# A change to a kernel

A Trainium2 kernel in Tile for eight cores. Each change is traced through the code before it is run; then its result is given, and at the end why.

## The inputs

From the reference program:

~~~python
D_MODEL = 1024
BATCH = 1
SEQ = 256
DEPTH = 2
CHUNK = 64
Q_BLOCK = 128
D_FF = 2816
NORM_EPS = 1e-6
A_HEADS = 4
A_QK_DIM = 64
A_V_DIM = 2 * A_QK_DIM
A_WIDTH = A_HEADS * A_V_DIM
A_COLS = 3 * A_WIDTH
B_HEAD_DIM = 64
B_WIDTH = D_MODEL - A_WIDTH
B_HEADS = B_WIDTH // B_HEAD_DIM
B_DECAY_RANK = 64
B_A_RANK = 64
B_GATE_RANK = 128
B_VRES_RANK = 32
B_LN_EPS = 64e-5
B_COLS = 3 * B_WIDTH + B_DECAY_RANK + B_A_RANK + B_GATE_RANK
B_SPLITS = [B_WIDTH, 2 * B_WIDTH, 3 * B_WIDTH, 3 * B_WIDTH + B_DECAY_RANK,
            3 * B_WIDTH + B_DECAY_RANK + B_A_RANK]
EVEN_IN = A_COLS + B_COLS
C_HEADS = 4
C_QK_DIM = D_MODEL // C_HEADS
C_V_DIM = 2 * C_QK_DIM
C_QK_WIDTH = C_HEADS * C_QK_DIM
C_V_WIDTH = C_HEADS * C_V_DIM
ODD_IN = 2 * C_QK_WIDTH + 2 * C_V_WIDTH
N_EVEN = (DEPTH + 1) // 2
N_ODD = DEPTH // 2
kernel_name = 'hybrid_diffattn_rwkv7_retention_macaron'
~~~

The reference program's inputs, by name, type and shape, before any split over the cores:

~~~text
x: bfloat16 [1, 256, 1024]
norms: bfloat16 [2, 6, 1024]
ffn_wgu: bfloat16 [2, 2, 1024, 5632]
ffn_wd: bfloat16 [2, 2, 2816, 1024]
even_w_in: bfloat16 [1, 1024, 3328]
even_w_out: bfloat16 [1, 1024, 1024]
diff_lam: bfloat16 [1, 4, 64]
diff_subln: bfloat16 [1, 128]
rwkv_mu: bfloat16 [1, 1792]
rwkv_vec: bfloat16 [1, 7, 512]
rwkv_w_up: bfloat16 [1, 64, 512]
rwkv_a_up: bfloat16 [1, 64, 512]
rwkv_g_up: bfloat16 [1, 128, 512]
rwkv_v0: bfloat16 [0, 512]
rwkv_v_down: bfloat16 [0, 512, 32]
rwkv_v_up: bfloat16 [0, 32, 512]
odd_w_in: bfloat16 [1, 1024, 6144]
odd_w_out: bfloat16 [1, 2048, 1024]
~~~

## The kernel

This version passes the check below. Parts that the changes do not touch are left out, as marked.

~~~python
import math
import numpy as np
import ml_dtypes
import concourse.bass as bass
import concourse.tile as tile
from concourse import mybir
BF = mybir.dt.bfloat16
F32 = mybir.dt.float32
I32 = mybir.dt.int32
A = mybir.AluOpType
AF = mybir.ActivationFunctionType
NR = 8
SEQ = 256
D = 1024
T = 128
KT = 8
FF = 352
FSZ = (128, 128, 96)
EXPH = math.exp(-0.5)
def input_shard_spec():
    ax = ("core_a", "core_b", "hbm")
    return {
        "ffn_wd": (None, None, ax, None),
        "odd_w_out": (None, ax, None),
        "rwkv_w_up": (None, None, ax),
        "rwkv_a_up": (None, None, ax),
        "rwkv_g_up": (None, None, ax),
        "rwkv_vec": (None, None, ax),
    }
def _shared_consts():
    p = np.arange(128)
    ident = np.eye(128, dtype=np.float32)
    ones = np.full((128, 128), 1.0 / 1024, np.float32)
    blk64 = (p[:, None] // 64 == p[None, :] // 64).astype(np.float32)
    cent = ident - blk64 / 64
    strict_u = (p[:, None] < p[None, :]).astype(np.float32)
    incl_u = (p[:, None] <= p[None, :]).astype(np.float32)
    strict_l = strict_u.T
    blk16 = (p[:, None] // 16 == p[None, :] // 16).astype(np.float32)
    parts = [ident, ones, cent, strict_u, incl_u, ones * 2, strict_u * blk16, strict_l * blk16]
    parts += [strict_l * (1 - blk16), blk64, blk64 / 64]
    return np.concatenate(parts, axis=1).astype(ml_dtypes.bfloat16)
def _core_consts():
    out = np.zeros((NR, 128, 256), np.float32)
    sb = np.zeros((NR, 128, 384), np.float32)
    i = np.arange(SEQ, dtype=np.float64)
    dist = np.abs(i[:, None] - i[None, :])
    allowed = (i[None, :] // 64) <= (i[:, None] // 64)
    for c in range(NR):
        h = c // 2
        slope = 2.0 ** (-8.0 / 4 * (h + 1))
        bias = np.where(allowed, -slope * dist, -1.0e30)
        sb[c, :, 0:128] = bias[0:128, 0:128]
        sb[c, :, 128:384] = bias[128:256, :]
        g = 1.0 - 2.0 ** (-5.0 - h)
        dm = np.where(allowed, np.exp(math.log(g) * dist), 0.0) / 16.0
        out[c, :, 0:128] = dm[0:128, 0:128].T
        out[c, :, 128:256] = dm[128:256, 0:128].T
    return out, sb.astype(ml_dtypes.bfloat16)
FILL = 0.5
MANUAL = {mybir.EngineType.PE}
MANUAL3 = {mybir.EngineType.PE, mybir.EngineType.Activation, mybir.EngineType.DVE}
class Conductor:
    def __init__(self, filler):
        self.streams, self.events, self.pe, self.filler = [], {}, 0.0, filler
    def add(self, gen, ready):
        self.streams.append([gen, ready, None])
    def run(self):
        while self.streams:
            best = None
            for s in self.streams:
                if s[2] is not None:
                    if s[2] not in self.events:
                        continue
                    s[1] = max(s[1], self.events[s[2]])
                    s[2] = None
                key = (max(s[1], self.pe), s[1])
                if best is None or key < best[0]:
                    best = (key, s)
            s = best[1]
            try:
                r = next(s[0])
            except StopIteration:
                self.streams.remove(s)
                continue
            if r[0] == "stop":
                self.events.setdefault("stopped", []).append(s)
                self.streams.remove(s)
            elif r[0] == "wait":
                s[2] = r[1]
            elif r[0] == "set":
                self.events[r[1]] = s[1] + r[2]
            elif r[0] == "spawn":
                self.add(r[1], s[1])
            else:
                start = max(s[1], self.pe)
                self.filler(start - self.pe)
                self.pe = start + r[0]
                s[1] = self.pe + r[1]
class K:
    def __init__(self, tc, ins, outs):
        self.tc, self.nc, self.ins, self.outs = tc, tc.nc, ins, outs
    def wt(self, H, shape, dt, tag, bufs=1):
        return self.work.tile(shape, dt, tag=f"{tag}{H}", name=f"{tag}{H}", bufs=bufs)
    def pmm(self, H, dt=F32):
        return self.ps.tile([128, 512 if dt is F32 else 1024], dt, tag=f"mm{H}", name=f"mm{H}", bufs=2)
    def pst(self, H, dt=F32):
        return self.ps.tile([128, 512 if dt is F32 else 1024], dt, tag=f"st{H}", name=f"st{H}", bufs=1)
    def pat(self, H, dt=F32):
        return self.ps.tile([128, 512 if dt is F32 else 1024], dt, tag="at", name="at", bufs=1)
    def rsq(self, H, src, parts, n, eps, tag):
        nc = self.nc
        ln = self.wt(H, [128, n], F32, tag + "l")[0:parts, :]
        out = self.wt(H, [128, n], F32, tag + "o")[0:parts, :]
        if eps is None:
            nc.scalar.activation(ln, src, AF.Ln)
        else:
            nc.scalar.activation(ln, src, AF.Ln, bias=eps[0:parts, :])
        nc.scalar.activation(out, ln, AF.Exp, scale=-0.5)
        return out
    def sig_of(self, out, e):
        self.nc.scalar.activation(e, e, AF.Ln, bias=self.one1[0:e.shape[0], :])
        self.nc.scalar.activation(out, e, AF.Exp, scale=-1.0)
    def wdma(self, out, in_):
        i = self.nc.sync.dma_start(out=out, in_=in_)
        if self.paced is not None:
            if len(self.paced) >= 3:
                self.tc.add_manual_dep(
                    i.ins, self.paced[-3].ins.name,
                    mybir.DependencyInfo(mybir.DependencyClass.Sync, mybir.DependencyReason.DATA),
                    reason="pace weight loads")
            self.paced.append(i)
    def load_all(self):
        nc, ins, W, C = self.nc, self.ins, self.wp, self.cp
        shared = nc.inline_tensor(_shared_consts(), name="shared_consts")
        masks, sbias = _core_consts()
        percore = nc.inline_tensor(masks, name="core_consts")
        sbias = nc.inline_tensor(sbias, name="score_bias")
        xa = [self.work.tile([128, D], BF, tag="big", name=f"xin{H}", bufs=4) for H in range(2)]
        sc = C.tile([128, 1408], BF, name="sc")
        nrow = C.tile([96, 128], BF, name="nrow")
        xo = C.tile([32, D], BF, name="xo")
        nc.sync.dma_start(out=xa[0][:], in_=ins["x"][0, 0:128, :])
        nc.scalar.dma_start(out=sc[:, 0:512], in_=shared[:, 0:512])
        nc.scalar.dma_start(out=nrow[:], in_=ins["norms"].rearrange("l i (k p) -> (l i k) p", p=128))
        nc.scalar.dma_start(out=xa[1][:], in_=ins["x"][0, 128:256, :])
        pid = nc.sync.partition_id()
        h = pid // 2
        m = pid % 2
        self.wgu, self.wd = {}, {}
        self.paced = None
        def ffn_gu(l, i, split):
            wg = W.tile([128, KT, 2 * FF], BF, tag="wgu", name=f"wgu{l}{i}", bufs=2)
            src = ins["ffn_wgu"]
            for k0 in range(0, KT, split):
                s = src[l, i, k0 * 128:(k0 + split) * 128, :].rearrange("(k p) (g c) -> p k g c", p=128, g=2)
                for g in range(2):
                    self.wdma(out=wg[:, k0:k0 + split, g * FF:(g + 1) * FF],
                                      in_=s[:, :, g, bass.ds(pid * FF, FF)])
            self.wgu[l, i] = wg
        def ffn_d(l, i):
            wd = W.tile([128, 3, D], BF, tag="wd", name=f"wd{l}{i}", bufs=2)
            s = ins["ffn_wd"]
            for j in range(2):
                self.wdma(out=wd[:, j, :], in_=s[l, i, j * 128:(j + 1) * 128, :])
            self.wdma(out=wd[0:96, 2, :], in_=s[l, i, 256:352, :])
            self.wd[l, i] = wd
        ffn_gu(0, 0, 2)
        for H in range(2):
            self.wdma(out=xo[16 * H:16 * H + 16, :], in_=ins["x"][0, bass.ds(pid * 16 + 128 * H, 16), :])
        ffn_d(0, 0)
        prow = C.tile([32, 128], BF, name="prow")
        nc.gpsimd.memset(prow[:], 0.0)
        mu = ins["rwkv_mu"]
        q = nc.sync
        two = lambda ap, n: ap.unsqueeze(1).to_broadcast([n, 2, 64])
        for i in range(3):
            self.wdma(out=prow[i:i + 1, :].rearrange("o (a c) -> o a c", a=2),
                      in_=two(mu[0:1, bass.ds(512 * i + pid * 64, 64)], 1))
        self.wdma(out=prow[3:5, :], in_=mu[0:1, 1536:1792].rearrange("o (a c) -> (o a) c", a=2))
        self.wdma(out=prow[5:12, :].rearrange("o (a c) -> o a c", a=2), in_=two(ins["rwkv_vec"][0, :, :], 7))
        self.wdma(out=prow[12:13, 0:64], in_=ins["diff_subln"][0:1, bass.ds(m * 64, 64)])
        wup = C.tile([64, 64], BF, name="wup")
        aup = C.tile([128, 64], BF, name="aup")
        gup = C.tile([128, 64], BF, name="gup")
        self.wdma(out=wup[:], in_=ins["rwkv_w_up"][0])
        self.wdma(out=aup[64:128, :], in_=ins["rwkv_a_up"][0])
        self.wdma(out=gup[:], in_=ins["rwkv_g_up"][0])
        self.wup, self.aup, self.gup = wup, aup, gup
        pb = C.tile([128, 384], BF, name="pb")
        self.wdma(out=pb[:], in_=sbias[bass.ds(pid, 1), :, :].rearrange("o p c -> p (o c)"))
        self.sbias = [pb[:, 0:128], pb[:, 128:384]]
        pc = C.tile([128, 256], F32, name="pc")
        self.dmask = [pc[:, 0:128], pc[:, 128:256]]
        lamr = C.tile([1, 256], BF, name="lamr")
        self.wdma(out=lamr[:], in_=ins["diff_lam"][0].rearrange("(o a) b -> o (a b)", o=1))
        self.nrow, self.prow, self.lamr = nrow, prow, lamr
        self.paced = []
        self.wdma(out=sc[:, 512:1408], in_=shared[:, 512:1408])
        self.xin, self.xo, self.sc = xa, xo, sc
        self.ident = sc[:, 0:128]
        self.ones = sc[:, 128:256]
        self.cent = sc[:, 256:384]
        self.su_iu = sc[:, 384:640]
        self.su_sl16 = sc[:, 768:1024]
        self.off16 = sc[:, 1024:1152]
        self.blk64 = sc[:, 1152:1280]
        self.mean64 = sc[:, 1280:1408]
        self.mean512 = sc[:, 640:768]
        we = W.tile([128, KT, 1024], BF, tag="win", name="we")
        src = ins["even_w_in"]
        cols = [(576, None, 256), (448, 2048 + pid * 64, 64), (384, 1536 + pid * 64, 64), (512, 2560 + pid * 64, 64),
                (0, h * 128, 128), (128, 512 + h * 128, 128), (256, 1024 + pid * 64, 64),
                (320, 1024 + h * 128 + (1 - m) * 64, 64)]
        for dst, off, n in cols:
            s = src[0, :, 3072:3328] if off is None else src[0, :, bass.ds(off, n)]
            self.wdma(out=we[:, :, dst:dst + n], in_=s.rearrange("(k p) c -> p k c", p=128))
        self.we = we
        woe = W.tile([128, D], BF, name="woe")
        self.wdma(out=woe[0:64, :], in_=ins["even_w_out"][0, bass.ds(pid * 64, 64), :])
        self.wdma(out=woe[64:128, :], in_=ins["even_w_out"][0, bass.ds(512 + pid * 64, 64), :])
        self.woe = woe
        ffn_gu(0, 1, 2)
        ffn_d(0, 1)
        ffn_gu(1, 0, 2)
        ffn_d(1, 0)
        woo = W.tile([128, 2, D], BF, name="woo")
        self.wdma(out=woo[:], in_=ins["odd_w_out"][0].rearrange("(j p) c -> p j c", p=128))
        self.woo = woo
        self.wdma(out=pc[:], in_=percore[bass.ds(pid, 1), :, :].rearrange("o p c -> p (o c)"))
        wo = W.tile([128, KT, 1024], BF, tag="win", name="wo")
        src = ins["odd_w_in"]
        for dst, off in ((0, h * 256), (256, 1024 + h * 256), (512, 2048 + pid * 256), (768, 4096 + pid * 256)):
            self.wdma(out=wo[:, :, dst:dst + 256],
                              in_=src[0, :, bass.ds(off, 256)].rearrange("(k p) c -> p k c", p=128))
        self.wo = wo
        ffn_gu(1, 1, 2)
        ffn_d(1, 1)
    def prep_small(self):
        nc, C, W = self.nc, self.cp, self.work
        pt = self.pst(0, BF)
        nc.tensor.transpose(pt[:, 0:96], self.nrow[:], self.ident[0:96, 0:96])
        g = C.tile([128, 2, 6, KT], F32, name="g")
        nc.vector.tensor_copy(g[:].rearrange("p l i k -> p (l i k)"), pt[:, 0:96])
        for i in (1, 5):
            nc.vector.tensor_scalar(g[:, :, i, :], g[:, :, i, :], 0.5, None, A.mult)
        self.g = g
    def prep_x(self):
        nc, C = self.nc, self.cp
        ptx = self.pst(1, BF)
        for k in range(KT):
            nc.tensor.transpose(ptx[:, k * 32:(k + 1) * 32], self.xo[:, k * 128:(k + 1) * 128], self.ident[0:32, 0:32])
        self.x, self.x2 = [], []
        for H in range(2):
            x = C.tile([128, KT, 16], F32, name=f"x{H}")
            nc.vector.tensor_copy(x[:], ptx[:, 0:256].rearrange("p (k t) -> p k t", k=KT)[:, :, H * 16:H * 16 + 16])
            self.x.append(x)
            x2 = C.tile([128, KT, 16], BF, name=f"x2{H}")
            nc.scalar.activation(x2[:], x[:], AF.Square)
            self.x2.append(x2)
    def prep_even(self):
        nc, C, W = self.nc, self.cp, self.work
        pt = self.pat(1, BF)
        nc.tensor.transpose(pt[:, 0:32], self.prow[:], self.ident[0:32, 0:32])
        pv = C.tile([128, 32], F32, name="pv")
        nc.vector.tensor_copy(pv[:], pt[:, 0:32])
        one_m = C.tile([128, 5], F32, name="one_m")
        nc.vector.tensor_scalar(one_m[:], pv[:, 0:5], -1.0, 1.0, A.mult, A.add)
        self.mu, self.one_m = pv, one_m
        v = lambda i: pv[:, 5 + i:6 + i]
        hw = C.tile([128, 4], F32, name="hw")
        nc.vector.tensor_scalar(hw[:, 0:2], pv[:, 5:7], -1.0, None, A.mult)
        nc.vector.tensor_scalar(hw[:, 2:3], v(3), -1.0, 1.0, A.mult, A.add)
        self.w0n, self.a0n, self.kaq = (hw[:, i:i + 1] for i in range(3))
        self.kk_g, self.ka, self.rk_g, self.lnw, self.lnb = v(2), v(3), v(4), v(5), v(6)
        sl = C.tile([64, 1], F32, name="sl")
        nc.vector.tensor_scalar(sl[:], pv[0:64, 12:13], 0.8, None, A.mult)
        self.subln = sl[:]
        lp = C.tile([1, 2, 64], F32, name="lp")
        lr = self.lamr[:].rearrange("o (a b) -> o a b", a=4)
        nc.vector.tensor_mul(lp[:, 0, :], lr[:, 0, :], lr[:, 1, :])
        nc.vector.tensor_mul(lp[:, 1, :], lr[:, 2, :], lr[:, 3, :])
        ls = C.tile([1, 2], F32, name="ls")
        nc.vector.reduce_sum(ls[:], lp[:], axis=mybir.AxisListType.X)
        nc.scalar.activation(ls[:], ls[:], AF.Exp)
        lam = C.tile([1, 1], F32, name="lam")
        nc.vector.scalar_tensor_tensor(lam[:], ls[:, 1:2], -1.0, ls[:, 0:1], A.mult, A.add)
        nc.vector.tensor_scalar(lam[:], lam[:], -1.0, -0.2, A.mult, A.add)
        onef = C.tile([1, 128], F32, name="onef")
        nc.vector.memset(onef[:], 1.0)
        pl = self.pat(1)
        nc.tensor.matmul(pl[:, 0:1], lhsT=onef[:], rhs=lam[:], start=True, stop=True)
        nlam = C.tile([128, 1], F32, name="nlam")
        nc.vector.tensor_copy(nlam[:], pl[:, 0:1])
        self.nlam = nlam[:]
        self.zerof = C.tile([128, 128], F32, name="zerof")
        nc.vector.memset(self.zerof[:], 0.0)
    def first_h(self, H):
        nc = self.nc
        x = self.xin[H]
        sq = self.work.tile([128, D], BF, tag="junk", name="fsq")
        ss = self.wt(H, [128, 1], F32, "fss")
        nc.scalar.activation(sq[:], x[:], AF.Square, scale=1.0 / 32, accum_out=ss[:])
        rs = self.rsq(H, ss[:], 128, 1, self.eps6, "fr")
        dg = self.wt(H, [128, 128], BF, "fdg")
        nc.vector.tensor_scalar(dg[:], self.ident[:], rs, None, A.mult)
        hT = self.work.tile([128, KT, T], BF, tag="big", name="fh", bufs=4)
        for hb in range(2):
            pt = self.pmm(H)
            for k in range(4):
                nc.tensor.matmul(pt[:, k * 128:(k + 1) * 128], lhsT=x[:, (4 * hb + k) * 128:(4 * hb + k + 1) * 128],
                                 rhs=dg[:], start=True, stop=True)
            if hb == 0:
                g0 = self.g[:, 0, 0, 0:4].unsqueeze(2).to_broadcast([128, 4, T])
                nc.vector.tensor_tensor(hT[:, 0:4, :], pt[:].rearrange("p (k t) -> p k t", k=4), g0, A.mult)
            else:
                for k in range(4, 8):
                    nc.scalar.mul(hT[:, k, :], pt[:, (k - 4) * 128:(k - 3) * 128], self.g[:, 0, 0, k:k + 1])
        yield (600, 1200)
        return lambda k: hT[:, k, :]
    def mmk(self, out, w, c0, n, h):
        for k in range(KT):
            self.nc.tensor.matmul(out, lhsT=w[:, k, c0:c0 + n], rhs=h(k), start=(k == 0), stop=(k == KT - 1))
    def out_proj(self, H, lhs_list, rhs_list, extra=None):
        nc = self.nc
        n = 128 + (16 if extra is not None else 0)
        part = self.part.tile([128, NR, n], BF, tag=f"part{n}", name="part", bufs=2 if n == 128 else 1)
        for hb in range(2):
            ps = self.pmm(H)
            for j, (wt, rt) in enumerate(zip(lhs_list, rhs_list)):
                for mi in range(4):
                    mt = hb * 4 + mi
                    nc.tensor.matmul(ps[:, mi * 128:(mi + 1) * 128], lhsT=wt[:, mt * 128:(mt + 1) * 128], rhs=rt,
                                     start=(j == 0 and mi == 0), stop=(j == len(lhs_list) - 1 and mi == 3))
            o = part[:, :, hb * 64:(hb + 1) * 64].rearrange("p s (m t) -> p m s t", m=4)
            i = ps[:].rearrange("p (m s t) -> p m s t", m=4, s=NR)
            if hb == 0:
                nc.scalar.copy(o, i)
            else:
                nc.vector.tensor_copy(o, i)
            if hb == 0:
                yield (256 * len(lhs_list), 0)
        if extra is not None:
            nc.vector.tensor_copy(part[:, :, 128:144], extra)
        return part
    def exchange_rs(self, key, part, n=128):
        cc = self.cc
        land = self.lands[key]
        lv = land[:].rearrange("p (r f) -> p r f", r=NR)
        sem = self.sems.pop(0)
        inc = cc.remote_dma_broadcast_einops(lv, part[:], remote_sem=sem, rearrange="R p S f -> S p R f")
        cc.wait_inc(sem, inc, acquire=[land[:]])
        return lv
    def exchange_ag(self, key, src, n):
        cc = self.cc
        land = self.lands[key]
        lv = land[:].rearrange("p (r f) -> p r f", r=NR)
        sem = self.sems.pop(0)
        inc = cc.remote_dma_broadcast_einops(lv, src, remote_sem=sem, repeat="R p f -> S p R f")
        cc.wait_inc(sem, inc, acquire=[land[:]])
        return lv
    def reduce_norm(self, H, lv, gi, gnext, key, scale=None):
        nc = self.nc
        if scale is None:
            f = self.pst(H)
            for r in range(NR):
                nc.tensor.matmul(f[:, 0:128], lhsT=self.ident, rhs=lv[:, r, 0:128], start=(r == 0), stop=(r == NR - 1))
        else:
            f = yield from scale(lv)
        fv = f[:, 0:128].rearrange("p (k t) -> p k t", k=KT)
        S = self.wt(H, [128, KT, 48], BF, "S48")
        x = self.x[H]
        nc.scalar.activation(S[:, :, 0:16], fv, AF.Square)
        fg = self.wt(H, [128, KT, 16], F32, "fg")
        gb = self.g[:, gi[0], gi[1], :].unsqueeze(2).to_broadcast([128, KT, 16])
        nc.vector.tensor_tensor(fg[:], fv, gb, A.mult)
        n = 16
        if gnext is not None:
            n = 48
            nc.vector.scalar_tensor_tensor(S[:, :, 16:32], x[:], 2.0, fg[:], A.mult, A.mult)
            nc.scalar.activation(S[:, :, 32:48], fg[:], AF.Square)
        yield (540, 900)
        ps = self.pat(H)
        for k in range(KT):
            nc.tensor.matmul(ps[:, 0:n], lhsT=self.ones, rhs=S[:, k, 0:n], start=(k == 0), stop=(k == KT - 1))
# ... lines 386 to 390 left out
        if gnext is None:
            nc.vector.tensor_tensor(fg[:], fg[:], rb, A.mult)
            nc.vector.tensor_tensor(x[:], x[:], fg[:], A.add)
            yield (200, 700)
            return None
        v = self.wt(H, [128, 16], F32, "vss")
        nc.vector.tensor_tensor(v[:], rs, ps[:, 32:48], A.mult)
        nc.vector.tensor_tensor(v[:], v[:], ps[:, 16:32], A.add)
        nc.vector.tensor_tensor(v[:], v[:], rs, A.mult)
        nc.vector.tensor_tensor(v[:], v[:], ps[:, 48:64], A.add)
        rs2 = self.rsq(H, v[:], 128, 16, self.eps6, "r2")
        nc.vector.tensor_tensor(fg[:], fg[:], rb, A.mult)
        nc.vector.tensor_tensor(x[:], x[:], fg[:], A.add)
        xg = self.wt(H, [128, KT, 16], F32, "xg")
        gb2 = self.g[:, gnext[0], gnext[1], :].unsqueeze(2).to_broadcast([128, KT, 16])
# ... lines 406 to 408 left out
        nc.scalar.activation(self.x2[H][:], x[:], AF.Square)
        lv = self.exchange_ag(("a",) + key + (H,), hs[:].rearrange("p t k -> p (t k)"), 128)
        hv = lv.rearrange("p r (t k) -> p (r t) k", k=KT)
        yield (300, 3700)
        return lambda k: hv[:, :, k]
    def ffn(self, l, i, h, H):
# ... lines 415 to 417 left out
        s = self.wt(H, [128, 3, T], F32, "fs")
        bank = [self.pmm(H), self.pmm(H), self.pst(H)]
        reg = lambda n: bank[n // 2][:, (n % 2) * 128:(n % 2) * 128 + 128]
        def silu(sz, j0, j1, g):
            o = s[0:sz, j0:j1, :]
            nc.scalar.activation(o, g, AF.Exp, scale=-1.0)
            self.sig_of(o, o)
            nc.vector.tensor_tensor(o, o, g, A.mult)
# ... lines 426 to 442 left out
    def a_proj(self, H, h):
        nc, E, we = self.nc, self.ep, self.we
        q = self.qA[H]
        kv = E.tile([128, 2, T], BF, name=f"kv{H}")
        ps = self.pst(0) if H == 0 else self.ps.tile([128, 512], F32, tag="dm", name="ap", bufs=1)
# ... lines 448 to 464 left out
    def a_core(self, H):
# ... lines 466 to 468 left out
        n = nk * 128
        pscs = self.pat(H) if H == 0 else self.pmm(1)
        for mp in range(2):
            o = mp * 256
# ... lines 473 to 484 left out
        for mp in range(2):
            e = self.wt(H, [128, 256], F32, f"e{mp}")[:, 0:n]
            nc.scalar.activation(e, pscs[:, mp * 256:mp * 256 + n], AF.Exp, bias=nmx[:, mp:mp + 1], accum_out=sm[:, mp:mp + 1])
            es.append(e)
        yield
        rc = self.wt(H, [128, 2], F32, "rc")
# ... lines 491 to 496 left out
        p = self.wt(H, [128, 256], BF, "pp")[:, 0:n]
        nc.vector.scalar_tensor_tensor(p, es[0], rc[:, 0:1], t, A.mult, A.add)
        yield
        ptp = self.pat(H, BF)
        for kb in range(nk):
            nc.tensor.transpose(ptp[:, kb * 128:(kb + 1) * 128], p[:, kb * 128:(kb + 1) * 128], self.ident[:])
# ... lines 503 to 505 left out
        yield
        po = self.pat(H)
        for kb in range(nk):
            nc.tensor.matmul(po[:, 0:128], lhsT=pT[:, kb * 128:(kb + 1) * 128], rhs=self.vA[kb],
# ... lines 510 to 520 left out
        yield
        pr = self.pat(H)
        nc.tensor.matmul(pr[0:64, 0:128], lhsT=oa[:], rhs=dg[:], start=True, stop=True)
        yield
        nc.vector.tensor_scalar(self.mixT[H][0:64, :], pr[0:64, 0:128], self.subln, None, A.mult)
        yield
    ZT = {"wa": (576, 128), "k": (448, 64), "r": (384, 64), "v": (512, 64), "g": (704, 128)}
    def zproj(self, H, t, h):
        z = self.z[t]
        c0, n = self.ZT[t]
        if n == 128:
            self.mmk(z[:, 1 + 128 * H:129 + 128 * H], self.we, c0, n, h)
        else:
            self.mmk(z[64 * H:64 * H + 64, 1:129], self.we, c0, n, h)
    def even_first(self, h):
        self.z = {"wa": self.pmm(0), "k": self.pmm(0)}
        rv = self.pmm(1)
        self.z["r"], self.z["v"] = rv[:, 0:129], rv[:, 256:385]
        self.z["g"] = self.pmm(1)
        for t in ("wa", "k", "r", "v", "g"):
            self.nc.vector.memset(self.z[t][0:self.ZT[t][1], 0:1], 0.0)
        for t in ("wa", "k", "r", "v", "g"):
            self.zproj(0, t, h)
            if t in "krv":
                self.nc.vector.tensor_copy(self.z[t][64:128, 0:1], self.z[t][0:64, T:T + 1])
            yield (530, 0)
    def shifted(self, t, i, n, out, on_act):
        nc, z = self.nc, self.z[t]
        za = self.wt("J", [128, n], F32, f"za{n}", 2)
        if on_act:
            nc.scalar.mul(za[:], z[:, 1:n + 1], self.one_m[:, i:i + 1])
        else:
            nc.vector.tensor_scalar(za[:], z[:, 1:n + 1], self.one_m[:, i:i + 1], None, A.mult)
        nc.vector.scalar_tensor_tensor(out[:], z[:, 0:n], self.mu[:, i:i + 1], za[:], A.mult, A.add)
        return out
    def even_b(self):
# ... lines 557 to 577 left out
        r = self.shifted("r", 0, T, jt("r"), False)
        vec.tensor_scalar(tw[0:64, :], tf, -2.0, 1.0, A.mult, A.add)
        v = self.shifted("v", 2, T, jt("v"), False)
        vb = jt("vb", BF)
        nc.gpsimd.tensor_copy(vb[:], v[:])
        yield "z"
        pa = self.pst(1)
        for H, hs in halves:
            nc.tensor.matmul(pa[hs, 0:128], lhsT=self.aup[64:128, :], rhs=xs[64:128, H * 128:H * 128 + 128],
# ... lines 587 to 593 left out
        act(th[:], pu[:, 0:128], AF.Exp, scale=-1.0, bias=self.w0n)
        vec.tensor_scalar(rm[:], pa[:, 128:256], 1e-24, None, A.max)
        act(th[:], th[:], AF.Ln, bias=one)
        act(av[:], pa[:, 0:128], AF.Exp, scale=-1.0, bias=self.a0n)
        act(th[:], th[:], AF.Exp, scale=-1.0)
        act(av[:], av[:], AF.Ln, bias=one)
        S = jt("S", F32, 1 + T)
        nc.gpsimd.memset(S[:, 0:1], 0.0)
        vec.tensor_tensor_scan(S[:, 1:T + 1], th[:], self.zerof[:], 0.0, A.add, A.add)
        rnl = jt("rnl")
        act(rnl[:], rm[:], AF.Ln)
# ... lines 605 to 625 left out
        nc.gpsimd.tensor_scalar(rr[:], r[:], self.rk_g, None, A.mult)
        nc.gpsimd.tensor_scalar(kf[:], av[:], self.ka, self.kaq, A.mult, A.add)
        nc.gpsimd.tensor_mul(kp[:], k[:], kf[:])
        rk = jt("rk", BF)
# ... lines 630 to 636 left out
        UT = jt("UT", BF, 512, 2)
# ... lines 638 to 644 left out
        NM = jt("NM", BF, 256, 2)
        To, UR = jt("To", BF, 256), jt("UR", BF, 256)
        AR = jt("AR", BF, 512)
        X = jt("X", BF, 192)
# ... lines 649 to 654 left out
        for step in range(3):
            U = lambda H: UT[:, H * 256:H * 256 + 128]
            Tt = lambda H: UT[:, H * 256 + 128:H * 256 + 256]
            pq = [self.pst(0), self.pst(1)]
            for H in range(2):
                nc.tensor.matmul(pq[H][:, 0:128], lhsT=Tt(H), rhs=U(H), start=True, stop=True)
                nc.tensor.matmul(pq[H][:, 128:256], lhsT=U(H), rhs=Tt(H), start=True, stop=True)
            UT = jt("UT", BF, 512, 2)
# ... lines 663 to 671 left out
            pn = self.ps.tile([128, 512], F32, tag="dm", name="pn", bufs=1)
            for H in range(2):
                nc.tensor.matmul(hh(pn, H), lhsT=UT[:, H * 256 + 128:H * 256 + 256], rhs=hh(NM, H), start=True, stop=True)
            NM2 = jt("NM", BF, 256, 2)
            vec.tensor_tensor(NM2[:], pn[:, 0:256], NM[:], A.add)
            NM = NM2
            if step == 0:
# ... lines 679 to 691 left out
        def evac(P, pp, n):
            for H in range(2):
                nc.scalar.copy(P[:, H * 256:H * 256 + n], pp[H][:, 0:n])
        pp = [self.pst(0), self.pst(1)]
        for H in range(2):
            nc.tensor.matmul(pp[H][:, 0:128], lhsT=hh(To, H), rhs=hh(NM, H), start=True, stop=True)
            nc.tensor.matmul(pp[H][:, 128:256], lhsT=hh(NM, H), rhs=hh(To, H), start=True, stop=True)
        P = jt("UT", BF, 512, 2)
# ... lines 700 to 706 left out
        for lev in range(3):
            if lev < 2:
                p2 = [self.pst(0), self.pst(1)]
                for H in range(2):
                    P0, P1 = P[:, H * 256:H * 256 + 128], P[:, H * 256 + 128:H * 256 + 256]
# ... lines 712 to 717 left out
            if lev < 2:
                P = jt("UT", BF, 512, 2)
# ... lines 720 to 723 left out
            elif lev == 1:
                nc.vector.tensor_tensor(y2[:], y[:], pyl[:, 0:192], A.add)
            else:
                nc.vector.scalar_tensor_tensor(y2[:], pyl[:, 0:192], -1.0, y[:], A.mult, A.subtract)
            y = y2
            yield f"lev{lev}"
        bkt, el, g, bonus = self.jx
        pst = self.pmm(1)
        nc.tensor.matmul(pst[64:128, 0:64], lhsT=bkt[:, 64:128], rhs=vc[:, 0:64], start=True, stop=False)
        nc.tensor.matmul(pst[64:128, 0:64], lhsT=bkt[:, 0:64], rhs=y[:, 0:64], start=False, stop=True)
        pQ = self.pst(0)
        nc.tensor.matmul(pQ[64:128, 0:128], lhsT=y[:, 128:192], rhs=hh(UR, 1), start=True, stop=True)
        S0 = jt("S0", BF, 64)
        nc.vector.tensor_scalar(S0[64:128, :], pst[64:128, 0:64], el[64:128, 0:1], None, A.mult)
        Q = jt("Q", BF)
        nc.vector.tensor_tensor(Q[64:128, :], pQ[64:128, 0:128], ar[64:128, 128:256], A.add)
        py = self.pmm(0)
        for H, hs in halves:
# ... lines 742 to 750 left out
        yield (64, 450)
        pv = self.pst(1)
        nc.tensor.matmul(pv[:, 0:128], lhsT=self.mean64, rhs=sqy[:], start=True, stop=True)
        rs = self.rsq("J", pv[:, 0:128], 128, T, self.eps5, "rv")
        yield
        nc.vector.tensor_tensor(yg[:], yg[:], rs, A.mult)
        for H, hs in halves:
            nc.vector.tensor_tensor(self.mixT[H][64:128, :], yg[hs, :], bonus[hs, :], A.add)
        yield (64, 1500)
    def even_extra(self):
# ... lines 761 to 775 left out
        nc.vector.tensor_mul(bonus[:], pb[:, 0:128], v[:])
        nc.gpsimd.tensor_scalar(bonus[:], bonus[:], self.lnb, None, A.add)
        yield
        ptb = self.pmm(1, BF)
# ... lines 780 to 788 left out
        pg = self.ps.tile([128, 512], F32, tag="dm", name="pg", bufs=1)
# ... lines 790 to 797 left out
    def odd(self, H, h):
        nc, W, E = self.nc, self.work, self.ep
        wo = self.wo
        qk = E.tile([128, 4, T], BF, name=f"oqk{H}")
        ps = self.pmm(H)
        for c in range(4):
            self.mmk(ps[:, c * 128:(c + 1) * 128], wo, c * 128, 128, h)
            yield (520, 0)
        nc.scalar.copy(qk[:].rearrange("p c t -> p (c t)"), ps[:])
        psv = self.pmm(H)
        for k in range(KT):
            nc.tensor.matmul(psv[:, 0:256], lhsT=h(k), rhs=wo[:, k, 512:768], start=(k == 0), stop=(k == KT - 1))
        v = E.tile([128, 256], BF, name=f"ov{H}")
        nc.vector.tensor_copy(v[:], psv[:, 0:256])
        self.okT[H], self.ov[H] = qk, v
        yield (1030, 0)
        if H == 0:
            yield ("set", "oqk0", 500)
        psg = self.pmm(H)
        for c in range(2):
            self.mmk(psg[:, c * 128:(c + 1) * 128], wo, 768 + c * 128, 128, h)
            yield (520, 0)
        sg = self.wt(H, [128, 256], F32, "e0")
        nc.scalar.activation(sg[:], psg[:, 0:256], AF.Exp, scale=-1.0)
        self.sig_of(sg[:], sg[:])
        nc.vector.tensor_tensor(sg[:], sg[:], psg[:, 0:256], A.mult)
        nk = H + 1
        if H == 1:
            yield ("wait", "oqk0")
        pss = self.pmm(H)
        sd = self.wt(H, [128, 2, T], BF, "sd")
        for kb in range(nk):
            for d in range(2):
                nc.tensor.matmul(pss[:, kb * 128:(kb + 1) * 128], lhsT=self.okT[kb][:, 2 + d, :], rhs=qk[:, d, :],
                                 start=(d == 0), stop=(d == 1))
        for kb in range(nk):
            msk = self.dmask[0] if kb == H else self.dmask[1]
            nc.vector.tensor_tensor(sd[:, kb, :], pss[:, kb * 128:(kb + 1) * 128], msk, A.mult)
        yield (128 * nk, 500)
        py = self.pmm(H)
        for vt in range(2):
            for kb in range(nk):
                nc.tensor.matmul(py[:, vt * 128:(vt + 1) * 128], lhsT=self.ov[kb][:, vt * 128:(vt + 1) * 128],
                                 rhs=sd[:, kb, :], start=(kb == 0), stop=(kb == nk - 1))
        sq = self.wt(H, [128, 2, T], BF, "pT")
        nc.scalar.activation(sq[:].rearrange("p a t -> p (a t)"), py[:, 0:256], AF.Square)
        yield (128 * nk, 500)
        pq = self.pst(H)
        for vt in range(2):
            nc.tensor.matmul(pq[:, 0:128], lhsT=self.mean512, rhs=sq[:, vt, :], start=(vt == 0), stop=(vt == 1))
        z = self.wt(H, [128, 2, T], BF, "pp")
        nc.vector.tensor_tensor(z[:].rearrange("p a t -> p (a t)"), py[:, 0:256], sg[:], A.mult)
        yield (128, 0)
        part = yield from self.out_proj(H, [self.woo[:, 0, :], self.woo[:, 1, :]], [z[:, 0, :], z[:, 1, :]],
                             extra=pq[:, 0:128].rearrange("p (s t) -> p s t", s=NR))
        lv = self.exchange_rs(("r", 1, 1, H), part, 144)
        yield (512, 2500)
        return lv
    def odd_scale(self, H):
        def go(lv):
            nc = self.nc
            pp = self.pmm(H)
            for hh in range(4):
                for m in range(2):
                    nc.tensor.matmul(pp[:, hh * 128:(hh + 1) * 128], lhsT=self.ident, rhs=lv[:, 2 * hh + m, 0:128],
                                     start=(m == 0), stop=(m == 1))
            sv = lv[:, :, 128:144].rearrange("p (h m) t -> p h m t", m=2)
            sp = self.wt(H, [128, 4, 16], F32, "osp")
            nc.vector.tensor_tensor(sp[:], sv[:, :, 0, :], sv[:, :, 1, :], A.add)
            rs = self.rsq(H, sp[:].rearrange("p h t -> p (h t)"), 128, 64, self.eps6, "or")
            rsv = rs.rearrange("p (h t) -> p h t", h=4)
            o = self.wt(H, [128, 4, KT, 16], BF, "oscl")
            for h2 in range(2):
                nc.vector.tensor_tensor(
                    o[:, 2 * h2:2 * h2 + 2], pp[:, h2 * 256:(h2 + 1) * 256].rearrange("p (h k t) -> p h k t", h=2, k=KT),
                    rsv[:, 2 * h2:2 * h2 + 2, :].unsqueeze(2).to_broadcast([128, 2, KT, 16]), A.mult)
            yield (540, 1200)
            f = self.pst(H)
            for hh in range(4):
                nc.tensor.matmul(f[:, 0:128], lhsT=self.ident, rhs=o[:, hh, :, :].rearrange("p k t -> p (k t)"),
                                 start=(hh == 0), stop=(hh == 3))
            return f
        return go
    def finish(self, H):
        nc, W = self.nc, self.work
        x = self.x[H]
        xb = self.wt(H, [128, 16, KT], BF, "xb")
        nc.vector.tensor_copy(xb[:].rearrange("p t k -> p k t"), x[:])
        yield (1, 300)
        pt = self.pst(H, BF)
        nc.tensor.transpose(pt[:, 0:128], xb[:].rearrange("p t k -> p (t k)"), self.ident[:])
        o = self.wt(H, [128, 128], BF, "ho")
        nc.vector.tensor_copy(o[:], pt[:, 0:128])
        lv = self.exchange_ag(("a", 1, 2, H), o[:], 128)
        dst = self.outs[0][0, H * 128:(H + 1) * 128, :].rearrange("(r t) (k d) -> (t k) r d", t=16, k=KT)
        (nc.sync if H == 0 else nc.scalar).dma_start(out=dst, in_=lv)
    def run(self):
        from contextlib import ExitStack
        tc, nc = self.tc, self.nc
        with ExitStack() as st:
            pool = lambda name, bufs: st.enter_context(tc.sbuf_pool(name=name, bufs=bufs))
            self.wp = pool("w", 1)
            self.cp = pool("c", 1)
            self.ep = pool("e", 1)
            self.lp = pool("l", 1)
            self.work = pool("work", 1)
            self.part = pool("part", 2)
            self.ps = st.enter_context(tc.psum_pool(name="ps", bufs=1))
            self.lands = {}
            for l in range(2):
                for s in range(3):
                    for H in range(2):
                        n = NR * (144 if (l == 1 and s == 1) else 128)
                        self.lands["r", l, s, H] = self.lp.tile([128, n], BF, name=f"lr{l}{s}{H}")
                    for H in range(2):
                        self.lands["a", l, s, H] = self.lp.tile([128, NR * 128], BF, name=f"la{l}{s}{H}")
            outs = [t[:] for t in self.lands.values()]
            self.qA, self.hh = {}, {}
            for H in range(2):
                q = self.ep.tile([128, 2, T], BF, name=f"q{H}")
                nc.gpsimd.memset(q[:], 0.0)
                self.qA[H] = q
            self.kT, self.vA, self.okT, self.ov = {}, {}, {}, {}
            with tc.collective(replica_groups=[list(range(8))], shared_outs=outs, sems=24) as cc:
                self.cc = cc
                self.sems = list(cc.sems)
                cst = self.cp.tile([128, 3], F32, name="cst")
                for i, val in enumerate((1.0, 1e-6, 64e-5)):
                    nc.vector.memset(cst[:, i:i + 1], val)
                self.one1, self.eps6, self.eps5 = (cst[:, i:i + 1] for i in range(3))
                nc.scalar.preload_act_table_set("natural_log_exp_and_others")
                self.load_all()
                self.prep_small()
                self.mixT = [self.ep.tile([128, T], BF, name=f"mix{H}") for H in range(2)]
                cond = Conductor(self.keep_warm)
                self.dummy = self.ps.tile([128, 512], F32, tag="dm", name="dm", bufs=1)
                cond.add(self.main(0), 4500)
                cond.add(self.main(1), 7000)
                with tc.manual_schedule(engines=MANUAL):
                    cond.run()
                with tc.manual_schedule(engines=MANUAL3):
                    self.even_mixer()
                for n, st in enumerate(sorted(cond.events.pop("stopped"), key=lambda st: st[1])):
                    cond.add(st[0], cond.pe + 2300 + 600 * n)
                self.dummy = self.ps.tile([128, 512], F32, tag="dm", name="dm2", bufs=1)
                with tc.manual_schedule(engines=MANUAL):
                    cond.run()
    def even_mixer(self):
        b, x = self.even_b(), self.even_extra()
        a = [self.a_proj(0, self.hh[0]), self.a_proj(1, self.hh[1])]
        c = [self.a_core(0), self.a_core(1)]
        a0, a1, c0, c1 = a[0], a[1], c[0], c[1]
        order = [(b, "z"), a0, a0, (b, "up"), a0, (b, "el"), (b, "g"), a1, a1, a1, (b, "ab"), a0, (x, "xg"), a1,
                 (b, "ps1"), c0, c0, (b, "sq"), c0, (b, "nm"), c0, c0, x, (b, "sq"), c1, c0, (b, "nm"), c0, c1, c0, x,
                 (b, "sq"), c0, x, (b, "nm"), c1, b, c0, c1, c0, (b, "lev0"), c0, c1, c0, x, c1, (b, "lev1"), x, c1,
                 (b, "lev2"), c1, x, b, c1, b, c1, b, c1, c1, b, c1]
        for gen in order:
            if isinstance(gen, tuple):
                gen, name = gen
                assert next(gen) == name
            else:
                next(gen)
        for gen in a + c + [b, x]:
            assert next(gen, None) is None
        self.even_lv = []
        for H in range(2):
            gen = self.out_proj(H, [self.woe], [self.mixT[H][:]])
            while True:
                try:
                    next(gen)
                except StopIteration as e:
                    part = e.value
                    break
            self.even_lv.append(self.exchange_rs(("r", 0, 1, H), part))
    def keep_warm(self, gap):
        for _ in range(int((gap - 400) * FILL / 230) if gap > 400 else 0):
            self.nc.tensor.matmul(self.dummy[:], lhsT=self.ident, rhs=self.sc[:, 0:512], start=True, stop=True)
    def main(self, H):
        h = yield from self.first_h(H)
        for l in range(2):
            lv = yield from self.ffn(l, 0, h, H)
            if l == 0 and H == 0:
                self.prep_x()
                self.prep_even()
            h = yield from self.reduce_norm(H, lv, (l, 1), (l, 2), (l, 0))
            if l == 0:
                self.hh[H] = h
                if H == 0:
                    yield from self.even_first(h)
                yield ("stop",)
                lv = self.even_lv[H]
            else:
                lv = yield from self.odd(H, h)
            h = yield from self.reduce_norm(H, lv, (l, 3), (l, 4), (l, 1), self.odd_scale(H) if l else None)
            lv = yield from self.ffn(l, 1, h, H)
            h = yield from self.reduce_norm(H, lv, (l, 5), (1, 0) if l == 0 else None, (l, 2))
        yield from self.finish(H)
def kernel(tc, ins, outs):
    K(tc, ins, outs).run()
~~~

## The check

Each version is built for the chip and then run in the instruction-level simulator with its race detector on. The run must end, and the outputs must be finite and agree with the reference within bounds. A version can fail by a data race, a semaphore race, a deadlock, NaN or inf, wrong values, a read of memory that it has not written, or a refusal by the build. The simulator fills memory that was never written with NaN and refuses most reads of bytes that still belong to an earlier tile. Tile gives a tile its slot at its first write; tiles of one tag take their slots in the order in which the code first writes them, while other ready work may be reordered; a deadlock over slots is found when the kernel is built.

## Change 1, to the kernel above

~~~diff
--- before.py
+++ after.py
@@ -63,8 +63,8 @@
 class Conductor:
     def __init__(self, filler):
         self.streams, self.events, self.pe, self.filler = [], {}, 0.0, filler
-    def add(self, gen, ready):
-        self.streams.append([gen, ready, None])
+    def add(self, gen, ready, rank=0):
+        self.streams.append([gen, ready, None, rank])
     def run(self):
         while self.streams:
             best = None
@@ -74,7 +74,7 @@
                         continue
                     s[1] = max(s[1], self.events[s[2]])
                     s[2] = None
-                key = (max(s[1], self.pe), s[1])
+                key = (max(s[1], self.pe), s[3])
                 if best is None or key < best[0]:
                     best = (key, s)
             s = best[1]
@@ -247,7 +247,7 @@
         self.g = g
     def prep_x(self):
         nc, C = self.nc, self.cp
-        ptx = self.pst(1, BF)
+        ptx = self.pat(1, BF)
         for k in range(KT):
             nc.tensor.transpose(ptx[:, k * 32:(k + 1) * 32], self.xo[:, k * 128:(k + 1) * 128], self.ident[0:32, 0:32])
         self.x, self.x2 = [], []
@@ -932,13 +932,13 @@
                 cond = Conductor(self.keep_warm)
                 self.dummy = self.ps.tile([128, 512], F32, tag="dm", name="dm", bufs=1)
                 cond.add(self.main(0), 4500)
-                cond.add(self.main(1), 7000)
+                cond.add(self.main(1), 7000, 1)
                 with tc.manual_schedule(engines=MANUAL):
                     cond.run()
                 with tc.manual_schedule(engines=MANUAL3):
                     self.even_mixer()
                 for n, st in enumerate(sorted(cond.events.pop("stopped"), key=lambda st: st[1])):
-                    cond.add(st[0], cond.pe + 2300 + 600 * n)
+                    cond.add(st[0], cond.pe + 2300 + 600 * n, n)
                 self.dummy = self.ps.tile([128, 512], F32, tag="dm", name="dm2", bufs=1)
                 with tc.manual_schedule(engines=MANUAL):
                     cond.run()
~~~

### Trace

1. Hunks in order.
 - `Conductor.add` takes `rank=0`; each entry becomes `[gen, ready, None, rank]`.
 - In `run`, the key's second member becomes `s[3]` in place of `s[1]`. This changes the order in which the two generators emit code, hence PE order under `MANUAL`.
 - `prep_x`: `ptx` moves from tag `st1` to tag `at` (bufs=1, bf16, 1024 wide).
 - `main(1)` gets rank 1; re-added streams get rank `n`.

2. List layout. Indices 0 to 2 keep their meaning, and `s[2] = r[1]`, `s[1] = ...` still hit the right slots. The spawn call `self.add(r[1], s[1])` has a default rank. The sort key `st[1]` is still the ready time. Equal keys leave the first entry chosen, because `<` is strict. Nothing fails in Python.

3. PSUM total: mm0 2, mm1 2, st0 1, st1 1, at 1, dm 1 = 8 banks. `ptx` adds no tag, so 8 remains.

4. `ptx` in `at`. Eight transposes write columns 0:256 in bf16, 32 partitions in and 128 out; k=0 writes 0:32, k=4 writes 128:160, k=7 writes 224:256. The two DVE copies read 0:256 through a stride, so all bytes are written. Is `at` wanted again too soon? `prep_even` follows at once with `pt = self.pat(1, BF)`, then `pl = self.pat(1)`. The PE transpose of `prow` needs `ptx` released, which needs only `tensor_copy(x[:], ptx...)` for H=0 and 1, and those need only earlier PE work. `pt` needs the `pv` copy; `pl` needs `lam`, which comes from `lamr`. Each wait points backwards in PE order.

5. Can the other stream hold `at` across `prep_x`? Printed early users are `reduce_norm`'s `ps` and the prep functions. When s0 calls `prep_x`, s1 is in `first_h` or `ffn`, or at most in a later `reduce_norm`. `ffn` prints `bank = [self.pmm(H), self.pmm(H), self.pst(H)]`, so a half-issued s1 `ffn` holds mm1, mm1 and st1, not `at`. The old `st1` choice would have met exactly that bank; the move removes that encounter. Lines 386 to 390 are left out and no yield there is assumed.

6. Conductor first trips. s0: start 4500, cost (600,1200), pe=5100, ready 6300. Next keys are (6300,0) and (7000,1), so s0 enters `ffn`. From then, whenever both are ready at `pe`, s0 wins where formerly the older ready time did. s1 advances only in s0's latencies.

7. Question: does `even_first` now come before s1 finishes with mm1? It takes `rv = self.pmm(1)` and `self.z["g"] = self.pmm(1)`, both mm1 slots, and these stay live until `even_mixer`. If s1 had still to issue an mm1 tile in `ffn` or `out_proj`, its PE wait would depend on later code: a deadlock at build. s0 must first spend the `ffn` latencies and the exchange after `out_proj`, then (540,900), then (300,3700), before it enters `even_first`. With `mmk` at about 530 per eight matmuls, six gate/up groups cost about 3200 and 24 down matmuls about 1500. The unseen `ffn` yields set the exact times; on these sizes s1's gate/up fits in s0's exchange wait, and its down projection fits in the 3700 gap. After that s1 uses `pst(1)` and `pat`, which `even_first` does not hold. The margin is thinner than before, but no printed line shows the crossing.

8. Second phase. `main(0)` would normally stop first, after five (530,0) yields without latency, so n=0 falls to it. If the sort reversed them, H=1 would still meet `yield ("wait", "oqk0")` before reading `self.okT[0]`; `continue` skips it until s0 sets the event.

9. `part144` has one buffer. `out_proj` yields (512,0) between halves, so s0 stays ready at `pe`, and rank 0 resumes it at once. s1 cannot slip its own `out_proj` between s0's halves. This is firmer than the old key.

10. Weights: `wgu` and `wd` have two slots, so (1,1) waits on both streams' use of (0,1). s0 reaches `ffn(1,1)` only after several exchanges, in whose latencies s1 advances through `ffn(0,1)`. No cycle appears. Semaphores: `self.sems.pop(0)` still gives each of the 24 exchanges its own one, in the same SPMD order on every core.

11. Weighing. The riskiest new access is `ptx` in `at`; the two copies in `prep_x` free it before `pt`. The remaining doubt is a slot deadlock at `even_first`, possible but not shown. The forecast is a pass, with deadlock the likeliest failure.

Verdict before the run: it passes the check (chance of passing: 75 in 100).

### Result

The version passed the check.

## Why change 1 passed

A near version deadlocked:

~~~text
concourse.bass_interp.DeadlockException: Deadlock detected!
Tile st1_475 (needed by I-476, InstMatmult from kernel.py::252) is waiting for a slot of tag 'st1' (without tag= or offset=, a tile's tag is its name) of pool 'ps' (bufs=1); all of that tag's slots are held by st1_425.
Tile wgu10_222 (needed by I-223, InstDMACopy from kernel.py::125) is waiting for a slot of tag 'wgu' of pool 'w' (bufs=2); all of that tag's slots are held by wgu00_162, wgu01_209.
If the tiles on a line above must be live at the same time, raise bufs= for their tag or give some of them another tag.
[cut]
~~~

From that version to this one:

~~~diff
--- before.py
+++ after.py
@@ -248,5 +248,5 @@
     def prep_x(self):
         nc, C = self.nc, self.cp
-        ptx = self.pst(1, BF)
+        ptx = self.pat(1, BF)
         for k in range(KT):
             nc.tensor.transpose(ptx[:, k * 32:(k + 1) * 32], self.xo[:, k * 128:(k + 1) * 128], self.ident[0:32, 0:32])
~~~

The weak place is `prep_x`. It runs inside `main(0)` after that stream's first `ffn`, and its transposes are PE instructions in the emitted order because `MANUAL` holds PE.

With the key's second member now `s[3]`, `main(0)` wins every tie at `pe`. It can therefore reach `prep_x` while `main(1)` is part way through `ffn`, whose `bank = [self.pmm(H), self.pmm(H), self.pst(H)]` takes the only `st1` slot. With `ptx` still in `st1`, the near version has "Tile st1_475 (needed by I-476" waiting on `st1_425`, likely that `ffn` bank. The matmuls that would lead to its release come later in PE order, so neither moves. `wgu10_222` still waiting on `wgu00_162` fits a `main(1)` that has not finished the first gate/up.

`ptx = self.pat(1, BF)` closes this: `ffn`'s printed bank list takes nothing from `at`, and the two `tensor_copy` reads of `ptx` need no later PE work before `prep_even` takes the slot.

In the kernel before the change, `ptx` also stood in `st1`. The old key member `s[1]` ran the stream that had been ready longer, which likely kept `main(1)` out of that position. The rule comes from the code and the message. Tile found the cycle, so the near version gave no program.

On a chip. No chip run of this version is shown, and a pass in the simulator leaves that open.

The trace in hindsight. Step 5 decided it: it names `st1` as held by `main(1)` in `ffn` and shows that the move to `at` removes the encounter. The near version's message confirms this.

Step 7 is likely wrong in "on these sizes s1's gate/up fits in s0's exchange wait". `prep_x` comes after that wait, and there the near version has `st1_425` held and `wgu00_162` unreleased, so gate/up was likely unfinished. Step 7 rested on unseen `ffn` yields; the pass settles its doubt about `mm1` at `even_first`.

Recounted: 8 banks, 24 exchanges, 6 x 530 = 3180, `out_proj` yield 256 x 2 = 512. These agree with the trace.

To carry over. When a change alters which of two generators emits PE work first under a manual schedule, check each single-slot PSUM tag that one stream takes while the other may hold it across a yield, and whether the holder's release needs PE work emitted later.
